# A change to a kernel

A Trainium2 kernel in Tile. Each change is traced through the code before it is run; then its result is given, and at the end why.

## The inputs

From the reference program:

~~~python
D_MODEL = 2048
BATCH = 1
SEQ = 256
DEPTH = 1
CHUNK = 64
Q_BLOCK = 128
SB_HEAD_DIM = 128
SB_WIDTH = D_MODEL // 4
SB_HEADS = SB_WIDTH // SB_HEAD_DIM
FOX_HEAD_DIM = 128
FOX_WIDTH = D_MODEL // 4
FOX_HEADS = FOX_WIDTH // FOX_HEAD_DIM
RWKV_HEAD_DIM = 64
RWKV_WIDTH = D_MODEL // 2
RWKV_HEADS = RWKV_WIDTH // RWKV_HEAD_DIM
DECAY_LORA = 64
AAA_LORA = 64
GATE_LORA = 160
RWKV_IN = 3 * RWKV_WIDTH + DECAY_LORA + AAA_LORA + GATE_LORA
N_BRANCHES = 3
N_IN = 3 * SB_WIDTH + 3 * FOX_WIDTH + FOX_HEADS + RWKV_IN + N_BRANCHES * D_MODEL
D_FF = 4 * D_MODEL
RMS_EPS = 1e-6
RWKV_GN_EPS = 64e-5
kernel_name = 'hybrid_sb_fox_rwkv7_block'
_drawn_inputs = setup_inputs
def setup_inputs(seed: int = 0) -> dict:
    key = jax.random.key(seed)
    ks = jax.random.split(key, 24)
    L, D = DEPTH, D_MODEL
    def nrm(k, shape, scale):
        return jax.random.normal(k, shape, jnp.float32) * scale
    return {
        'x': nrm(ks[0], (BATCH, SEQ, D), 1.0),
        'norm_mix_pre': 1.0 + nrm(ks[1], (L, D), 0.05),
        'norm_mix_post': 1.0 + nrm(ks[2], (L, D), 0.05),
        'norm_mlp_pre': 1.0 + nrm(ks[3], (L, D), 0.05),
        'norm_mlp_post': 1.0 + nrm(ks[4], (L, D), 0.05),
        'w_in': nrm(ks[5], (L, D, N_IN), D ** -0.5),
        'b_forget': 1.0 + nrm(ks[6], (L, FOX_HEADS), 0.5),
        'rwkv_mu': jax.random.uniform(ks[7], (L, RWKV_IN), jnp.float32),
        'rwkv_w0': nrm(ks[8], (L, RWKV_WIDTH), 0.5),
        'rwkv_w_up': nrm(ks[9], (L, DECAY_LORA, RWKV_WIDTH), 0.5 * DECAY_LORA ** -0.5),
        'rwkv_a0': nrm(ks[10], (L, RWKV_WIDTH), 0.1),
        'rwkv_a_up': nrm(ks[11], (L, AAA_LORA, RWKV_WIDTH), 0.5 * AAA_LORA ** -0.5),
        'rwkv_g_up': nrm(ks[12], (L, GATE_LORA, RWKV_WIDTH), GATE_LORA ** -0.5),
        'rwkv_k_k': 0.85 + nrm(ks[13], (L, RWKV_WIDTH), 0.05),
        'rwkv_k_a': 1.0 + nrm(ks[14], (L, RWKV_WIDTH), 0.05),
        'rwkv_r_k': nrm(ks[15], (L, RWKV_HEADS, RWKV_HEAD_DIM), 0.1),
        'rwkv_ln_w': 1.0 + nrm(ks[16], (L, RWKV_WIDTH), 0.05),
        'rwkv_ln_b': nrm(ks[17], (L, RWKV_WIDTH), 0.01),
        'w_branch_a': nrm(ks[18], (L, SB_WIDTH, D), SB_WIDTH ** -0.5),
        'w_branch_b': nrm(ks[19], (L, FOX_WIDTH, D), FOX_WIDTH ** -0.5),
        'w_branch_c': nrm(ks[20], (L, RWKV_WIDTH, D), RWKV_WIDTH ** -0.5),
        'w_out': nrm(ks[21], (L, D, D), D ** -0.5),
        'w_mlp_up': nrm(ks[22], (L, D, D_FF), D ** -0.5),
        'w_mlp_down': nrm(ks[23], (L, D_FF, D), D_FF ** -0.5),
    }
def setup_inputs(seed=0):
    import zlib
    import numpy as np
    out = dict(_drawn_inputs(seed))
    spreads = {}
    factors = {'rwkv_k_k': 52.361, 'rwkv_ln_w': 2.799, 'rwkv_ln_b': 25.048}
    for name, (base, spread) in spreads.items():
        noise = np.random.default_rng([zlib.crc32(name.encode()), seed]).standard_normal(out[name].shape)
        drawn = base * np.exp(spread * noise) if base else spread * noise
        out[name] = __import__('jax').numpy.asarray(drawn.astype(out[name].dtype))
    for name, factor in factors.items():
        out[name] = (out[name] * factor).astype(out[name].dtype)
    return out
~~~

## The kernel

This version passes the check below. Parts that the changes do not touch are left out, as marked.

~~~python
import math
from contextlib import ExitStack
import numpy as np
import concourse.bass as bass
import concourse.tile as tile
from concourse import mybir
from concourse._compat import with_exitstack
F32 = mybir.dt.float32
F32R = mybir.dt.float32r
AF = mybir.ActivationFunctionType
ALU = mybir.AluOpType
AX = mybir.AxisListType
PSUM = bass.MemoryType.PSUM
T = 256
D = 2048
KT = 16
AHEAD = 1
SETTLE = 2.6
US = 0.227
HALF = 1024
EPS = 1e-6
CE = -0.5 * math.exp(-0.5)
GN_EPS = 64e-5
ATT_SCALE = 128.0 ** -0.5
PC = {}
# ... lines 26 to 30 left out
NPAR = _c
MU_R, MU_K, MU_V, MU_X, MU_Y, MU_Z = 0, 8, 16, 24, 25, 26
CC = {}
# ... lines 34 to 38 left out
NCON = _c
@with_exitstack
def hybrid_block(ctx, tc, xt, x, gains, params, consts, lora, gup, wst, out):
    nc = tc.nc
    V, A, G, PE = nc.vector, nc.scalar, nc.gpsimd, nc.tensor
    cpool = ctx.enter_context(tc.tile_pool(name="cpool", bufs=1))
    wpool = ctx.enter_context(tc.tile_pool(name="wpool", bufs=1))
    pkpool = ctx.enter_context(tc.tile_pool(name="pkpool", bufs=1))
    tpool = ctx.enter_context(tc.tile_pool(name="tpool", bufs=1))
    pg = ctx.enter_context(tc.tile_pool(name="pg", bufs=1, space=PSUM))
    pm = ctx.enter_context(tc.tile_pool(name="pm", bufs=1, space=PSUM))
    uid = [0]
    def nm(s):
        uid[0] += 1
        return f"{s}_{uid[0]}"
    def gps():
        return pg.tile([128, 512], F32, tag="gps", name=nm("gps"), bufs=4)
    def mps():
        return pm.tile([128, 512], F32, tag="mps", name=nm("mps"), bufs=4)
    def pk():
        return pkpool.tile([128, 512], F32R, tag="pk", name=nm("pk"), bufs=24)
    def tmp(n=T):
        return tpool.tile([128, T], F32, tag="tmp", name=nm("tmp"), bufs=3)
    ident = cpool.tile([128, 128], F32, name="ident")
    par = cpool.tile([128, NPAR], F32, name="par")
    def C(name, r=slice(0, 128), lo=0, hi=None):
        c0, w = CC[name]
        if name == "ident":
            return ident[r, lo:w if hi is None else hi]
        return con[r, c0 - 128 + lo:c0 - 128 + (w if hi is None else hi)]
    def P(name, i=0, r=slice(0, 128)):
        return par[r, PC[name] + i:PC[name] + i + 1]
    done, at = {}, {}
    clock = [0.0]
    threads = []
    def mark(key, value=True):
        done[key], at[key] = value, clock[0]
    def start(gen):
        threads.append({"gen": gen, "need": None, "due": clock[0]})
    def step(th):
        if th["need"] is not None:
            if th["need"] not in at or clock[0] < at[th["need"]] + SETTLE:
                return False
            th["need"] = None
        if clock[0] < th["due"]:
            return False
        try:
            r = next(th["gen"])
        except StopIteration:
            threads.remove(th)
            return True
        if isinstance(r, str):
            th["need"] = r
        else:
            th["due"] = clock[0] + r
        return True
    def tick(us):
        clock[0] += us
        while any([step(th) for th in list(threads)]):
            pass
    def finish(key=None):
        while threads if key is None else key not in done:
            clock[0] += US
            tick(0.0)
    wpos = [0]
    order = []
    wq = []
    side = []
    def wraw(n=None):
        raw = wpool.tile([128, HALF], F32, tag="raw", name=nm("raw"), bufs=3)
        nc.sync.dma_start(out=raw, in_=wst[wpos[0] if n is None else n])
        wpos[0] = (wpos[0] if n is None else n) + 1
        return raw
    def wsplit(raw):
        hi = wpool.tile([128, HALF], F32R, tag="whi", name=nm("whi"), bufs=3)
        lo = wpool.tile([128, HALF], F32R, tag="wlo", name=nm("wlo"), bufs=3)
        A.activation(hi, raw, AF.Copy)
        V.tensor_tensor(lo, raw, hi.bitcast(F32), ALU.subtract)
        wq.append((hi, lo))
    def wnext():
        while len(wq) < 1 + AHEAD and (order or wpos[0] < wst.shape[0]):
            wsplit(wraw(order.pop(0) if order else None))
            if side:
                side.pop(0)()
        return wq.pop(0)
    def gemm(ps, hi, lo, pks, first, last, tick=lambda us: None):
        n = len(pks)
        for i in range(n - 1 if last else n):
            PE.matmul(ps, hi[:, i * 128:i * 128 + 128], pks[i], start=first and i == 0, stop=False)
            if i % 3 == 2:
                tick(3 * US)
        for i in range(n):
            PE.matmul(ps[:, 0:T], lo[:, i * 128:i * 128 + 128], pks[i][:, 0:T], start=False, stop=False)
            if i == 3:
                tick(4 * US)
        if last:
            PE.matmul(ps, hi[:, (n - 1) * 128:n * 128], pks[n - 1], start=False, stop=True)
        tick(4 * US)
    def unit(pks):
        ps = gps()
        for h in range(2):
            hi, lo = wnext()
            gemm(ps, hi, lo, pks[8 * h:8 * h + 8], h == 0, h == 1, tick)
        return ps
    def tok(pks, lag=1):
        ps = [gps(), gps()]
        n = len(pks)
        kept = []
        def prod(hl, k0, tt):
            for w, parts in ((hl[0], (0, T)), (hl[1], (0,))):
                for k in (k0, k0 + 1):
                    for part in parts:
                        c = part + tt * 128
                        PE.matmul(ps[tt], pks[k][:, c:c + 128], w[:, (k - k0) * 512:(k - k0) * 512 + 512],
                                  start=k == 0 and part == 0 and w is hl[0], stop=w is hl[1] and k == n - 1)
                    if k == k0 + 1 or w is hl[0]:
                        tick(2 * US)
        for k0 in range(0, n, 2):
            hl = wnext()
            if k0 >= n - 2 * lag:
                prod(hl, k0, 0)
                kept.append((hl, k0))
                continue
            for w, parts in ((hl[0], (0, T)), (hl[1], (0,))):
                for k in (k0, k0 + 1):
                    for tt in range(2):
                        for part in parts:
                            c = part + tt * 128
                            PE.matmul(ps[tt], pks[k][:, c:c + 128], w[:, (k - k0) * 512:(k - k0) * 512 + 512],
                                      start=k == 0 and part == 0 and w is hl[0], stop=False)
                        tick(len(parts) * US)
        yield ps[0]
        for hl, k0 in kept:
            prod(hl, k0, 1)
        yield ps[1]
    def evac(ps, dst):
        b = tmp()
        A.activation(b, ps[:, T:2 * T], AF.Copy)
        V.tensor_tensor(dst, ps[:, 0:T], b, ALU.add)
    def split(src, dst, scale=None):
        if scale is None:
            A.activation(dst[:, 0:T], src, AF.Copy)
            V.tensor_tensor(dst[:, T:], src, dst[:, 0:T].bitcast(F32), ALU.subtract)
        else:
            A.activation(dst[:, 0:T], src, AF.Copy, scale=scale)
            V.scalar_tensor_tensor(dst[:, T:], src, scale, dst[:, 0:T].bitcast(F32), ALU.mult, ALU.subtract)
    def rsqrt(y, m, t):
        A.activation(t, m, AF.Ln)
        A.activation(y, t, AF.Exp, scale=-0.5)
        V.tensor_tensor(t, y, y, ALU.mult)
        V.tensor_tensor(t, t, m, ALU.mult)
        V.tensor_scalar(t, t, -0.5, 1.5, ALU.mult, ALU.add)
        V.tensor_tensor(y, y, t, ALU.mult)
    p1 = ExitStack()
    written = ExitStack()
    written.enter_context(tc.manual_schedule(engines={mybir.EngineType.PE}))
    rp = p1.enter_context(tc.tile_pool(name="rp", bufs=1))
    con = rp.tile([128, NCON - 128], F32, name="con")
    def g1(w=T):
        return rp.tile([128, T], F32, tag="g1", name=nm("g1"), bufs=20)
    dum = cpool.tile([128, 1], F32, name="dum")
    G.memset(dum, 0.0)
    A.activation(dum, dum, AF.Tanh)
    X0 = rp.tile([128, KT, T], F32, tag="SC", name="x0", bufs=1)
    A6 = rp.tile([128, 6, T], F32, tag="b6", name="a6", bufs=1)
# ... lines 204 to 210 left out
    cst = cpool.tile([128, 4], F32, name="cst")
    for i, v in enumerate((CE, GN_EPS, -0.5)):
        G.memset(cst[:, i:i + 1], v)
    omu = cpool.tile([128, 27], F32, name="omu")
    wah = cpool.tile([128, 24], F32, name="wah")
    oka = cpool.tile([128, 8], F32, name="oka")
# ... lines 217 to 220 left out
    def xsplit(k):
        if k < 8:
            u = rp.tile([128, 512], F32R, tag="BK", name=nm("xpk"), bufs=8)
        elif k < 12:
            if k % 2 == 0:
                xt2.append(rp.tile([128, 2, 512], F32R, tag="XT", name=nm("xpk"), bufs=2))
            u = xt2[-1][:, k % 2, :]
        elif k == 12:
            u = rp.tile([128, 512], F32R, tag="At", name=nm("xpk"), bufs=2)
# ... lines 230 to 232 left out
        xpk.append(u)
    def first(n):
        wsplit(raws.pop(n) if n in raws else wraw(n))
        return wq.pop()
# ... lines 237 to 254 left out
    rstd = rp.tile([128, T], F32, tag="cs", name="rstd1", bufs=1)
# ... lines 256 to 264 left out
        ps = mps()
        for i in range(2):
            PE.matmul(ps[:, 0:T], C("ones"), A6[:, i, :], start=i == 0, stop=i == 1)
        ms, t = tmp(), tmp()
# ... lines 269 to 271 left out
    def normed(k):
        t = tmp()
        V.scalar_tensor_tensor(t, X0[:, k, :], P("g1", k), rstd, ALU.mult, ALU.mult)
        split(t, upk[k])
    qk = []
    for h in range(8):
        ps = qb[h] if h < 3 else unit(xpk)
# ... lines 279 to 287 left out
    side.extend(lambda k=k: normed(k) for k in range(10, KT))
    done["sbq"], done["sbk"] = qk[:4], qk[4:]
    def sb_mix():
        yield "sb"
        q, k, v = done["sbq"], done["sbk"], done["sbv"]
        B = rp.tile([128, 2, 4, 384], F32, tag="SC", name="sbt", bufs=1)
        z, t = B[:, 0], B[:, 1]
        m0 = rp.tile([128, 4, 384], F32, tag="b6", name="sbm", bufs=1)
        for h in range(4):
            ps = mps()
            PE.matmul(ps[:, 0:256], k[h][:, 0:128], q[h], start=True, stop=True)
            PE.matmul(ps[:, 256:384], k[h][:, 128:256], q[h][:, 128:256], start=True, stop=True)
            A.activation(z[:, h, :], ps[:, 0:384], AF.Copy, scale=ATT_SCALE)
        yield 2.0
        for hp in range(2):
            hs = slice(2 * hp, 2 * hp + 2)
            V.tensor_scalar(m0[:, hs], z[:, hs], 0.0, None, ALU.min)
            V.scalar_tensor_tensor(t[:, hs], m0[:, hs], 2.0, z[:, hs], ALU.mult, ALU.subtract)
            A.activation(t[:, hs], t[:, hs], AF.Exp)
            yield 3.0
        A.activation(t, t, AF.Ln, bias=1.0)
        for hp in range(2):
            hs = slice(2 * hp, 2 * hp + 2)
            V.tensor_tensor(t[:, hs], m0[:, hs], t[:, hs], ALU.subtract)
            V.tensor_tensor(z[:, hs], t[:, hs], z[:, hs], ALU.subtract)
            for h in (2 * hp, 2 * hp + 1):
                for c in (0, 256):
                    G.tensor_tensor(z[:, h, c:c + 128], z[:, h, c:c + 128], C("mst"), ALU.mult)
            yield 5.0 if hp == 0 else 8.0
        for hp in range(2):
            ps = mps()
            for i in range(2):
                h = 2 * hp + i
                PE.matmul(ps[:, i * 256:i * 256 + 256], C("trig"), z[:, h, 0:256], start=True, stop=False)
                PE.matmul(ps[:, i * 256 + 128:i * 256 + 256], C("ones"), z[:, h, 256:384], start=False, stop=True)
            V.tensor_tensor(m0[:, 2 * hp:2 * hp + 2, 0:256], ps.rearrange("p (a b) -> p a b", a=2),
                            t[:, 2 * hp:2 * hp + 2, 0:256], ALU.add)
            if hp == 0:
                yield 4.0
        ps = mps()
        PE.matmul(ps.rearrange("p (a b) -> p a b", a=4), C("trig"), z[:, :, 256:384], start=True, stop=True)
        V.tensor_tensor(m0[:, :, 256:384], ps.rearrange("p (a b) -> p a b", a=4), t[:, :, 256:384], ALU.add)
        yield 3.0
        for hp in range(2):
            hs = slice(2 * hp, 2 * hp + 2)
            A.activation(m0[:, hs], m0[:, hs], AF.Exp)
            for h in (2 * hp, 2 * hp + 1):
                for c in (0, 256):
                    G.tensor_tensor(m0[:, h, c:c + 128], m0[:, h, c:c + 128], C("mst"), ALU.mult)
            yield 2.0 if hp == 0 else 5.0
        out = []
        for h in range(4):
            ps = mps()
            PE.matmul(ps[:, 0:256], v[0][:, h * 128:h * 128 + 128], m0[:, h, 0:256], start=True, stop=False)
            PE.matmul(ps[:, 128:256], v[1][:, h * 128:h * 128 + 128], m0[:, h, 256:384], start=False, stop=True)
            y = pk()
            split(ps[:, 0:256], y)
            out.append(y)
            if h % 2:
                yield 2.5
        done["ya"] = out
    def fox_mix():
        yield "fox"
        q, k, v, f = done["foxq"], done["foxk"], done["foxv"], done["zz"]
        R = slice(32, 36)
        W = rp.tile([128, 16 * 256], F32, tag="SC", name="foxt", bufs=1)
        F6 = rp.tile([128, 6, T], F32, tag="b6", name="foxf", bufs=1)
# ... lines 355 to 362 left out
        A.activation(lf, lf, AF.Ln, bias=1.0)
# ... lines 364 to 367 left out
        ps = mps()
        for tt in range(2):
            PE.matmul(ps[:, tt * 4:tt * 4 + 4], lf[:, tt * 128:tt * 128 + 128], C("ident", R, 32, 36),
                      start=True, stop=True)
        sm = cpool.tile([128, 40], F32, name="foxsm")
        ct, mx, nm_, su, ri = (sm[:, 8 * i:8 * i + 8] for i in range(5))
# ... lines 374 to 426 left out
    def shift(ps, i, dst, n=128):
        b, t = tmp(), tmp()
        zp = rp.tile([128, T + 1], F32, tag="zp", name=nm("zp"), bufs=2)
        G.memset(zp[:, 0:1], 0.0)
        A.activation(b[0:n], ps[0:n, T:2 * T], AF.Copy)
        V.tensor_tensor(t[0:n], ps[0:n, 0:T], b[0:n], ALU.add)
        A.activation(zp[0:n, 1:T + 1], t[0:n], AF.Copy, scale=P("mu", i, slice(0, n)))
        V.scalar_tensor_tensor(dst, t[0:n], omu[0:n, i:i + 1], zp[0:n, 0:T], ALU.mult, ALU.add)
    yc = [None] * 8
    def rwkv_lora():
        yield "lora"
        xl, sy, zz = done["zx"], done["zy"], done["zz"]
        A.activation(xl[0:64], xl[0:64], AF.Tanh)
        for s in (sy, zz[0:32]):
            A.activation(s, s, AF.Tanh, scale=0.5)
            V.tensor_scalar(s, s, 0.5, 0.5, ALU.mult, ALU.add)
        yield 3.0
    def rwkv_half(hf):
        PR = range(4 * hf, 4 * hf + 4)
        xl, sy, sz = done["zx"], done["zy"], done["zz"]
        kn, kx = {}, {}
        B6 = rp.tile([128, 6, T], F32, tag="b6", name=nm("b6"), bufs=1)
        rin = [B6[:, i, :] for i in range(4)]
        lor = {}
        def lora_load(p):
            if p in PR:
                lor[p] = rp.tile([128, 128], F32, tag="lor", name=nm("lor"), bufs=2)
                nc.scalar.dma_start(out=lor[p], in_=lora[:, p * 128:p * 128 + 128])
# ... lines 455 to 461 left out
        for i2 in range(2):
# ... lines 463 to 466 left out
            sq.append(rp.tile([128, 2, T], F32, tag="At", name=nm("sq"), bufs=2))
            V.tensor_scalar(sq[i2], ps.rearrange("p (a b) -> p a b", a=2), 1e-24, None, ALU.max)
        for i2 in range(2):
            A.activation(B6[:, 2 * i2:2 * i2 + 2, :], sq[i2], AF.Ln, scale=float(2.0 ** 20))
        for i2 in range(2):
# ... lines 472 to 474 left out
        sc = B6[:, 4:6, :]
        for i2 in range(2):
# ... lines 477 to 484 left out
        SC = rp.tile([128, 32, 128], F32, tag="SC", name=nm("SC"), bufs=1)
        At, Bt, Kt, bon = {}, {}, {}, {}
        ecol = rp.tile([128, 4, 4], F32, tag="ecol", name=nm("ecol"), bufs=2)
        for i, p in enumerate(PR):
# ... lines 489 to 493 left out
            lw = rp.tile([128, T], F32, tag="lw", name=nm("lw"), bufs=1)
            c = rp.tile([128, T], F32, tag="cs", name=nm("cs"), bufs=1)
            th = rp.tile([128, T], F32, tag="tha", name=nm("tha"), bufs=1)
            em = rp.tile([128, T], F32, tag="em", name=nm("em"), bufs=1)
            ep = rp.tile([128, 4, 65], F32, tag="ep", name=nm("ep"), bufs=1)
# ... lines 499 to 511 left out
            kn[p] = rp.tile([128, T], F32, tag="kkr", name=nm("kkr"), bufs=1)
            V.scalar_tensor_tensor(kn[p], kx[p], P("kk", p), rin[i], ALU.mult, ALU.mult)
            V.scalar_tensor_tensor(th, th, 1.0, em, ALU.add, ALU.mult)
            At[p] = rp.tile([128, 4, 128], F32, tag="At", name=nm("At"), bufs=2)
            Bt[p] = rp.tile([128, 4, 128], F32, tag="BK", name=nm("Bt"), bufs=8)
# ... lines 517 to 545 left out
            Kt[p] = rp.tile([128, 4, 128], F32, tag="BK", name=nm("Kt"), bufs=8)
# ... lines 547 to 550 left out
        HC = (slice(0, 64), slice(64, 128))
        XT = []
        if hf:
            yield "gn0"
        for i2 in range(2):
# ... lines 556 to 560 left out
            X = rp.tile([128, 2, 4, 128], F32, tag="XT", name=nm("XT"), bufs=2)
# ... lines 562 to 564 left out
        U = rp.tile([64, 32, 32], F32, tag="b6", name=nm("U"), bufs=1)
        Ti = rp.tile([64, 32, 32], F32, tag="Ti", name=nm("Ti"), bufs=1)
        tp = rp.tile([64, T], F32, tag="kkr", name=nm("tp"), bufs=1)
# ... lines 568 to 581 left out
        TW = rp.tile([64, 32, 32], F32, tag="b6", name=nm("TW"), bufs=1)
        V.transpose(out=TW[0:32].rearrange("t l i -> t i l"), in_=Ti[0:32].rearrange("l t i -> l i t"))
# ... lines 584 to 588 left out
        ps = mps()
# ... lines 590 to 595 left out
        ps = mps()
        for j in range(32):
            PE.matmul(ps[32 * (j % 4):32 * (j % 4) + 32, j // 4 * 32:j // 4 * 32 + 32], TW[32:64, j, :],
                      SC[32:64, j, 32:64], start=True, stop=True)
        for g in range(4):
            A.activation(SC[0:32, g:32:4, 32:64], ps[32 * g:32 * g + 32, 0:256].rearrange("p (a b) -> p a b", a=8),
                         AF.Copy)
        yield 3.2
        PB = rp.tile([128, 4, 128], F32, tag="PB", name=nm("PB"), bufs=1)
        G.memset(PB, 0.0)
        y = {p: g1() for p in PR}
        def duo(ps, hc, d):
            return ps[hc, 128 * d:128 * d + 128].rearrange("p (a b) -> p a b", a=2)
        for c in range(4):
            ps = mps()
            if c:
                for h, hc in enumerate(HC):
                    for i, p in enumerate(PR):
                        PE.matmul(ps[hc, 64 * i:64 * i + 64], Bt[p][:, c, 0:64], PB[:, i, hc],
                                  start=i == 0, stop=False)
            for i in range(4):
                for h, hc in enumerate(HC):
                    PE.matmul(ps[hc, 64 * i:64 * i + 64], SC[64:128, i * 8 + h * 4 + c, 0:64],
                              XT[i // 2][64:128, i % 2, c, hc], start=c == 0 and i == 0, stop=i == 3)
            rhs = rp.tile([64, 4, 128], F32, tag="rh", name=nm("rh"), bufs=1)
            A.activation(rhs[:, :, HC[0]], ps[HC[0], 0:256].rearrange("p (a b) -> p a b", a=4), AF.Copy)
            V.tensor_copy(rhs[:, :, HC[1]], ps[HC[1], 0:256].rearrange("p (a b) -> p a b", a=4))
            yield 2.2
            ps = mps()
            for i in range(4):
                for h, hc in enumerate(HC):
                    PE.matmul(ps[hc, 64 * i:64 * i + 64], SC[0:64, i * 8 + h * 4 + c, 0:64], rhs[:, i, hc],
                              start=i == 0, stop=i == 3)
            for d in range(2):
                A.activation(XT[d][0:64, :, c, HC[0]], duo(ps, HC[0], d), AF.Copy)
                V.tensor_copy(XT[d][0:64, :, c, HC[1]], duo(ps, HC[1], d))
            yield 2.4
            psp, psy = mps() if c < 3 else None, mps()
            if c < 3:
                for i, p in enumerate(PR):
                    for h, hc in enumerate(HC):
                        PE.matmul(psp[hc, 64 * i:64 * i + 64], Kt[p][:, c, hc], XT[i // 2][:, i % 2, c, hc],
                                  start=i == 0, stop=i == 3)
            for i, p in enumerate(PR):
                for h, hc in enumerate(HC):
                    PE.matmul(psy[hc, 64 * i:64 * i + 64], XT[i // 2][:, i % 2, c, hc], SC[:, i * 8 + h * 4 + c, 64:128],
                              start=i == 0, stop=c == 0 and i == 3)
            if c:
                for i, p in enumerate(PR):
                    PE.matmul(psy[:, 64 * i:64 * i + 64], PB[:, i, :], Bt[p][:, c, 64:128], start=False, stop=i == 3)
            if c < 3:
                for h, hc in enumerate(HC):
                    s, e = PB[hc, :, hc], ecol[hc, :, c:c + 1].to_broadcast([64, 4, 64])
                    q = psp[hc, 0:256].rearrange("p (a b) -> p a b", a=4)
# ... lines 650 to 652 left out
                    else:
                        V.tensor_tensor(s, q, e, ALU.mult)
            for i, p in enumerate(PR):
                A.activation(y[p][:, c * 64:c * 64 + 64], psy[:, 64 * i:64 * i + 64], AF.Copy)
            yield 2.8
        start(gate_norm(hf, y, bon, sy, sz))
    def gate_norm(hf, y, bon, sy, sz):
        PR = range(4 * hf, 4 * hf + 4)
        gqs = {}
        def gup_load(p):
            if p in PR:
                gqs[p] = gq = rp.tile([128, 2, 128], F32, tag="gup", name=nm("gup"), bufs=2)
                G.memset(gq[:, 1, :], 0.0)
                nc.scalar.dma_start(out=gq[:, 0, :], in_=gup[0:128, 128 * p:128 * p + 128])
                nc.scalar.dma_start(out=gq[0:32, 1, :], in_=gup[128:160, 128 * p:128 * p + 128])
        gup_load(PR[0])
        for i2 in range(2):
            B4 = rp.tile([128, 4, T], F32, tag="XT", name=nm("gn"), bufs=2)
            B2 = rp.tile([128, 4, T], F32, tag="XT", name=nm("gn"), bufs=2)
            var, ri, sc = B4[:, 0:2, :], B4[:, 2:4, :], B2[:, 0:2, :]
            for i in range(2):
                A.activation(sc[:, i, :], y[PR[2 * i2 + i]], AF.Square)
            yield 2.4
            ps = mps()
            for i in range(2):
                PE.matmul(ps[:, i * T:i * T + T], C("bones"), sc[:, i, :], start=True, stop=True)
            A.activation(var, ps.rearrange("p (a b) -> p a b", a=2), AF.Identity, scale=1.0 / 64, bias=cst[:, 1:2])
            yield 1.5
            rsqrt(ri, var, sc)
            yield 6.0
            for i in range(2):
                p = PR[2 * i2 + i]
                V.tensor_tensor(y[p], y[p], ri[:, i, :], ALU.mult)
                A.activation(y[p], y[p], AF.Identity, scale=P("lnw", p), bias=P("lnb", p))
                V.tensor_tensor(y[p], y[p], bon[p], ALU.add)
                gup_load(p + 1)
                gq = gqs[p]
                ps = mps()
                PE.matmul(ps[:, 0:T], gq[:, 0, :], sy, start=True, stop=False)
                PE.matmul(ps[:, 0:T], gq[:, 1, :], sz, start=False, stop=True)
                V.tensor_tensor(y[p], ps[:, 0:T], y[p], ALU.mult)
                yc[p] = y[p]
                yield 2.5
        mark(f"gn{hf}")
    def mixers():
        yield from sb_mix()
        yield from fox_mix()
        yield from rwkv_lora()
        for hf in range(2):
            yield from rwkv_half(hf)
    start(mixers())
    def vtok():
        vs = []
        for ps in tok(upk):
            v = rp.tile([128, 512], F32, tag="BK", name=nm("vtok"), bufs=8)
            A.activation(v, ps, AF.Copy)
            vs.append(v)
        return vs
    g0 = 16 + 8 + 6 + 16 + 8 + 48
    order.extend(range(wpos[0], 24))
    order.extend((28, 29))
    order.extend(range(30, 54))
    order.extend(range(24, 28))
    order.extend(range(54, g0))
    for g in range(4):
        order.extend(range(g0 + 20 * g, g0 + 20 * g + 20))
    c0 = g0 + 80
    for g in (0, 2):
        for i in (0, 8):
            order.extend(c0 + 12 * (g + j) + k for j in range(2) for k in (range(8) if i == 0 else range(8, 12)))
    def low_rank(i):
        nme, n = (("zx", 128), ("zy", 128), ("zz", 36))[i]
        ps = unit(upk)
        z = rp.tile([128, T], F32, name=nme)
        if n < 128:
            G.memset(z, 0.0)
        shift(ps, MU_X + i, z[0:n], n)
        done[nme] = z
    done["sbv"] = vtok()
    mark("sb")
    low_rank(2)
    for s in ("q", "k"):
        lst = []
        for h in range(4):
            ps = unit(upk)
            t = g1()
            evac(ps, t)
            lst.append(t)
        done["fox" + s] = lst
    done["foxv"] = vtok()
    mark("fox")
    low_rank(0)
    low_rank(1)
    mark("lora")
    for hf in range(2):
        for s, mo in (("k", MU_K), ("r", MU_R), ("v", MU_V)):
            for p in range(4 * hf, 4 * hf + 4):
                ps = unit(upk)
                d = g1()
                shift(ps, mo + p, d)
                mark(f"{s}{p}", d)
    finish("yb")
    ya, yb = done["ya"], done["yb"]
    def gate(spare=False):
        ths = []
        for ps in tok(upk):
            if spare:
                th = [g1(), g1()]
            else:
                t = rp.tile([128, 512], F32, tag="th", name=nm("th"), bufs=3)
                th = [t[:, 0:T], t[:, T:]]
            if spare:
                for i in range(2):
                    A.activation(th[i], ps[:, i * T:i * T + T], AF.Tanh, scale=0.5)
            else:
                A.activation(t, ps, AF.Tanh, scale=0.5)
                th = [t]
            ths.append(th)
        return ths
    def branch(ys, ths, m, first):
        for tt, ps in enumerate(tok(ys)):
            n = 512 // len(ths[tt])
            for i, th in enumerate(ths[tt]):
                cs = slice(i * n, i * n + n)
                if first:
                    V.scalar_tensor_tensor(m[:, tt, cs], th, 1.0, ps[:, cs], ALU.add, ALU.mult)
                else:
                    V.scalar_tensor_tensor(th, th, 1.0, ps[:, cs], ALU.add, ALU.mult)
                    V.tensor_tensor(m[:, tt, cs], m[:, tt, cs], th, ALU.add)
    ms = []
    for g in range(4):
        m = rp.tile([128, 2, 512], F32, tag="m", name=nm("m"), bufs=4)
        branch(ya, gate(), m, True)
        branch(yb, gate(), m, False)
        ms.append(m)
    thc = [gate(), gate(True)]
    finish()
    ycp = []
    for p in range(8):
        y = pk()
        split(yc[p], y)
        ycp.append(y)
    mpk = []
    def turn(g):
        for j in range(4):
            ps = mps()
            for tt in range(2):
                PE.transpose(ps[:, tt * 128:tt * 128 + 128], ms[g][:, tt, j * 128:j * 128 + 128], C("ident"))
            u = pk()
            split(ps[:, 0:T], u, 0.5)
            mpk.append(u)
    branch(ycp, thc[0], ms[0], False)
    branch(ycp, thc[1], ms[1], False)
    thc = [gate(), gate(True)]
    turn(0)
    branch(ycp, thc[0], ms[2], False)
    turn(1)
    branch(ycp, thc[1], ms[3], False)
    turn(2)
    turn(3)
    written.close()
    p1.close()
    p2 = ctx.enter_context(tc.tile_pool(name="p2", bufs=1))
    def fm():
        return p2.tile([128, 7, 128], F32R, tag="fm", name=nm("fm"), bufs=16)
    def gain(n, tiles):
        t = [a.bitcast(F32) for a in tiles]
        return t, [lambda g=g: nc.sync.dma_start(out=t[g], in_=gains[n:n + 1, 512 * g:512 * g + 512]
                                                 .to_broadcast([128, 512])) for g in range(4)]
    def rstd_of(ss, eps, sums):
        if sums is None:
            sums = cpool.tile([128, 1], F32, name=nm("ssum"))
            V.tensor_reduce(sums, ss[:, 0:3], AX.X, ALU.add)
            V.tensor_scalar(sums, sums, 1.0 / D, eps, ALU.mult, ALU.add)
            return sums
        r = cpool.tile([128, 1], F32, name=nm("rs"))
        G.tensor_scalar(r, ss[:, 3:4], 1.0 / D, sums, ALU.mult, ALU.add)
        G.tensor_tensor(r, r, cst[:, 2:3], ALU.pow)
        return r
    g2, loads = gain(0, [fm().rearrange("p a b -> p (a b)")[:, 0:512] for _ in range(4)])
    x1 = [p2.tile([128, D], F32, tag="x1", name=nm("x1"), bufs=2) for _ in range(2)]
    for c in range(0, D, 512):
        for tt in range(2):
            loads.append(lambda tt=tt, c=c: nc.sync.dma_start(out=x1[tt][:, c:c + 512],
                                                              in_=x[tt * 128:tt * 128 + 128, c:c + 512]))
    side.extend(loads)
    mg = [p2.tile([128, D], F32, tag="y", name=nm("mg"), bufs=2) for _ in range(2)]
    def junk():
        return p2.tile([128, 512], F32, tag="junk", name=nm("junk"), bufs=2)
    def add_mixed(tt, c, w):
        V.scalar_tensor_tensor(x1[tt][:, c:c + w], mg[tt][:, c:c + w], r2[tt], x1[tt][:, c:c + w], ALU.mult, ALU.add)
    r2, sum2 = [], []
    ss2 = cpool.tile([128, 2, 4], F32, name="ss2")
    for g in range(4):
        gs = slice(512 * g, 512 * g + 512)
        for tt, ps in enumerate(tok(mpk, 4 if g == 3 else 1)):
            def gained():
                V.tensor_tensor(mg[tt][:, gs], ps, g2[g], ALU.mult)
            A.activation(junk(), ps, AF.Square, accum_out=ss2[:, tt, g:g + 1])
            if g < 3:
                gained()
# ... lines 854 to 860 left out
                    add_mixed(0, c, 512)
            else:
                pend = gained
    upk2 = []
    ss3 = cpool.tile([128, 2, 4], F32, name="ss3")
    trs = []
    def turned(k2, tt):
        for i in range(2):
            PE.transpose(trs[k2 // 2][:, i * T + tt * 128:i * T + tt * 128 + 128],
                         x1[tt][:, (k2 + i) * 128:(k2 + i) * 128 + 128], C("ident"))
    for k2 in range(0, KT, 2):
        while len(trs) < min(k2 // 2 + 4, 8):
            trs.append(mps())
            turned(2 * len(trs) - 2, 0)
        if k2 == 8:
            pend()
        add_mixed(1, 128 * k2, 256)
        turned(k2, 1)
        for i in range(2):
            u = pk()
            split(trs[k2 // 2][:, i * T:i * T + T], u, P("g3", k2 + i))
            upk2.append(u)
    AF_ = {1: 0, 2: 1, 4: 2, 7: 3, 5: 4, 6: 5, 3: 6}
# ... lines 884 to 900 left out
    def braw(q, c0, d, n):
        i, j = int(n[0]) - 1, int(n[1]) - 1
        u = base + 64 * q + 32 + 8 * (c0 // 512 + j) + 2 * d
        raw = p2.tile([128, HALF], F32, tag="raw2", name=nm("raw"), bufs=6)
        nc.sync.dma_start(out=raw.rearrange("p (r c) -> p r c", r=2),
                          in_=wst[u:u + 2, :, 512 * i:512 * i + 512].rearrange("r p c -> p r c"))
        return raw
    def parts(raw):
        wsplit(raw)
        return wq.pop()
    assert len(wq) == wpos[0] - base == AHEAD
    eps4, sum4 = [], []
    ss4 = cpool.tile([128, 2, 4], F32, name="ss4")
    ys = []
    hid, fmh, fml = {}, {}, {}
    def up(q, j):
        ps = [None]
        def run(hl, half):
            if half == 0:
                ps[0] = gps()
            gemm(ps[0], hl[0], hl[1], upk2[8 * half:8 * half + 8], half == 0, half == 1)
            if half:
                posts.append(post)
        def post():
# ... lines 925 to 935 left out
            if q == 0 and j in (8, 9):
                e = cpool.tile([128, 2], F32, name=nm("eps4"))
# ... lines 938 to 943 left out
    def forms(q, m):
        h = hid.pop((q, m))
        s = p2.tile([128, 4, 128], F32, tag="sfm", name=nm("sfm"), bufs=1)
        V.tensor_tensor(s[:, 0:2], h[:, 0:4:2], h[:, 3:4].to_broadcast([128, 2, 128]), ALU.subtract)
        V.tensor_tensor(s[:, 2], h[:, 0], s[:, 1], ALU.add)
        V.tensor_tensor(s[:, 3], s[:, 2], h[:, 1], ALU.subtract)
        hi, lo = fm(), fm()
        A.activation(hi[:, 0:3], h[:, 0:3], AF.Copy)
        A.activation(hi[:, 3:7], s, AF.Copy)
        V.tensor_tensor(lo[:, 0:3], h[:, 0:3], hi[:, 0:3].bitcast(F32), ALU.subtract)
        V.tensor_tensor(lo[:, 3:7], s, hi[:, 3:7].bitcast(F32), ALU.subtract)
        fmh[m], fml[m] = hi, lo
    def down(q, sb):
        Q, R, vx = {}, {}, {}
        c0 = 1024 * sb
        y11, y12 = ys[0][:, c0:c0 + 512], ys[0][:, c0 + 512:c0 + 1024]
        y21, y22 = ys[1][:, c0:c0 + 512], ys[1][:, c0 + 512:c0 + 1024]
        def add(a, b):
            V.tensor_tensor(R[a], R[a], R[b], ALU.add)
        def dma_add(a, b):
            G.dma_start(out=R[a], in_=R[b], accum_op=ALU.add)
# ... lines 965 to 987 left out
        def run(f, d, hl):
            if d == 0:
                Q[f] = gps() if f in (3, 7, 1) else mps()
            for i in range(2):
                a, b = fmh[2 * d + i][:, AF_[f], :], fml[2 * d + i][:, AF_[f], :]
                w, wl = (x[:, 512 * i:512 * i + 512] for x in hl)
                PE.matmul(Q[f], a, w, start=d == 0 and i == 0, stop=False)
                PE.matmul(Q[f], b, w, start=False, stop=False)
                PE.matmul(Q[f], a, wl, start=False, stop=d == 3 and i == 1)
            if d == 3:
                posts.append(lambda: post(f))
        def acc(y, p, op=ALU.add):
            V.tensor_tensor(y, y, p, op)
        def first(y, p, op=ALU.add):
            if q == 0:
                A.activation(y, p, AF.Copy, scale=1.0 if op == ALU.add else -1.0)
            else:
                acc(y, p, op)
# ... lines 1006 to 1025 left out
        def item(f, d):
            return (lambda: prep(f, d), lambda hl: run(f, d, hl))
# ... lines 1028 to 1033 left out
    ys.extend(p2.tile([128, D], F32, tag="y", name=nm("y"), bufs=2) for _ in range(2))
    hp = {}
    def split3(m):
        h = hid.pop((3, m))
        for i in range(2):
            t = fm().rearrange("p a b -> p (a b)")[:, 0:512]
            src = h[:, 0:4:3] if i == 0 else h[:, 1:3]
            hi = t[:, 0:T].rearrange("p (s t) -> p s t", s=2)
            A.activation(hi, src, AF.Copy)
            V.tensor_tensor(t[:, T:].rearrange("p (s t) -> p s t", s=2), src, hi.bitcast(F32), ALU.subtract)
            hp[2 * m + i] = t
    def later(f):
        return (None, lambda _: posts.append(f))
    def first3():
        wpos[0] = base + 3 * 64 + 32
        for _ in range(1 + AHEAD):
            wsplit(wraw())
# ... lines 1051 to 1068 left out
    for g in range(4):
        gs = slice(512 * g, 512 * g + 512)
        for tt, ps in enumerate(tok(hp, 3 if g == 3 else 1)):
# ... lines 1072 to 1074 left out
            def gained():
                V.tensor_tensor(yv, yv, g4[g], ALU.mult)
# ... lines 1077 to 1080 left out
            else:
                r4 = rstd_of(ss4[:, tt, :], None, sum4[tt])
                gained()
                for c in range(0, D, 512):
                    cs = slice(c, c + 512)
                    V.scalar_tensor_tensor(x1[tt][:, cs], ys[tt][:, cs], r4, x1[tt][:, cs], ALU.mult, ALU.add)
                    nc.sync.dma_start(out=out[tt * 128:tt * 128 + 128, cs], in_=x1[tt][:, cs])
def _cols(w, c0, n=128):
    b = w[:, c0:c0 + n]
    k = b.shape[0] // 128
    b = b.reshape(k, 128, n).transpose(1, 0, 2).reshape(128, k * n)
    return [b[:, i:i + HALF] for i in range(0, k * n, HALF)]
def _stream(w_in, wa, wb, wc, wo, wu, wd):
    o = []
    def tcols(w, c0):
        for r in range(0, w.shape[0], 256):
            o.extend(_cols(w[r:r + 256], c0, 512))
    def cols(w, c0):
        o.extend(_cols(w, c0))
    for base in (0, 1536):
# ... lines 1101 to 1112 left out
        for c0 in (4100, 3076, 5124):
# ... lines 1114 to 1133 left out
    same = (i[:, None] // 64 == i[None, :] // 64)
# ... lines 1135 to 1148 left out
    def col(v):
        return np.ascontiguousarray(v.reshape(-1, 128).T)
# ... lines 1151 to 1177 left out
def kernel(**inputs):
# ... lines 1179 to 1182 left out
    for name, a in _arrays(inputs).items():
        a = np.ascontiguousarray(a)
        arrays[f"in_{name}_dram"] = a
        args.append(nc.dram_tensor(f"in_{name}_dram", a.shape, mybir.dt.from_np(a.dtype),
                                   kind="ExternalInput").ap())
    args.append(nc.dram_tensor("out_0_dram", (T, D), F32, kind="ExternalOutput").ap())
# ... lines 1189 to 1194 left out
~~~

## The check

Each version is built for the chip and then run in the instruction-level simulator with its race detector on. The run must end, and the outputs must be finite and agree with the reference within bounds. A version can fail by a data race, a semaphore race, a deadlock, NaN or inf, wrong values, a read of memory that it has not written, or a refusal by the build. The simulator fills memory that was never written with NaN and refuses most reads of bytes that still belong to an earlier tile. Tile gives a tile its slot at its first write; tiles of one tag take their slots in the order in which the code first writes them, while other ready work may be reordered; a deadlock over slots is found when the kernel is built.

## Change 1, to the kernel above

~~~diff
--- before.py
+++ after.py
@@ -125,15 +125,14 @@
         n = len(pks)
         for i in range(n - 1 if last else n):
             PE.matmul(ps, hi[:, i * 128:i * 128 + 128], pks[i], start=first and i == 0, stop=False)
-            if i % 3 == 2:
-                tick(3 * US)
+            if i % 2:
+                tick(2 * US)
         for i in range(n):
             PE.matmul(ps[:, 0:T], lo[:, i * 128:i * 128 + 128], pks[i][:, 0:T], start=False, stop=False)
-            if i == 3:
-                tick(4 * US)
+            if i % 4 == 3:
+                tick(2 * US)
         if last:
             PE.matmul(ps, hi[:, (n - 1) * 128:n * 128], pks[n - 1], start=False, stop=True)
-        tick(4 * US)
     def unit(pks):
         ps = gps()
         for h in range(2):
@@ -620,7 +619,7 @@
             rhs = rp.tile([64, 4, 128], F32, tag="rh", name=nm("rh"), bufs=1)
             A.activation(rhs[:, :, HC[0]], ps[HC[0], 0:256].rearrange("p (a b) -> p a b", a=4), AF.Copy)
             V.tensor_copy(rhs[:, :, HC[1]], ps[HC[1], 0:256].rearrange("p (a b) -> p a b", a=4))
-            yield 2.2
+            yield 2.0
             ps = mps()
             for i in range(4):
                 for h, hc in enumerate(HC):
@@ -629,7 +628,7 @@
             for d in range(2):
                 A.activation(XT[d][0:64, :, c, HC[0]], duo(ps, HC[0], d), AF.Copy)
                 V.tensor_copy(XT[d][0:64, :, c, HC[1]], duo(ps, HC[1], d))
-            yield 2.4
+            yield 2.2
             psp, psy = mps() if c < 3 else None, mps()
             if c < 3:
                 for i, p in enumerate(PR):
@@ -654,7 +653,7 @@
                         V.tensor_tensor(s, q, e, ALU.mult)
             for i, p in enumerate(PR):
                 A.activation(y[p][:, c * 64:c * 64 + 64], psy[:, 64 * i:64 * i + 64], AF.Copy)
-            yield 2.8
+            yield 2.6
         start(gate_norm(hf, y, bon, sy, sz))
     def gate_norm(hf, y, bon, sy, sz):
         PR = range(4 * hf, 4 * hf + 4)
@@ -666,33 +665,34 @@
                 nc.scalar.dma_start(out=gq[:, 0, :], in_=gup[0:128, 128 * p:128 * p + 128])
                 nc.scalar.dma_start(out=gq[0:32, 1, :], in_=gup[128:160, 128 * p:128 * p + 128])
         gup_load(PR[0])
+        var = rp.tile([128, 4, T], F32, tag="XT", name=nm("gn"), bufs=2)
+        ri = rp.tile([128, 4, T], F32, tag="XT", name=nm("gn"), bufs=2)
+        sc = rp.tile([128, 4, T], F32, tag="Ti", name=nm("gn"), bufs=1)
+        for i, p in enumerate(PR):
+            A.activation(sc[:, i, :], y[p], AF.Square)
+            if i % 2:
+                yield 1.6
         for i2 in range(2):
-            B4 = rp.tile([128, 4, T], F32, tag="XT", name=nm("gn"), bufs=2)
-            B2 = rp.tile([128, 4, T], F32, tag="XT", name=nm("gn"), bufs=2)
-            var, ri, sc = B4[:, 0:2, :], B4[:, 2:4, :], B2[:, 0:2, :]
+            ps = mps()
             for i in range(2):
-                A.activation(sc[:, i, :], y[PR[2 * i2 + i]], AF.Square)
-            yield 2.4
-            ps = mps()
-            for i in range(2):
-                PE.matmul(ps[:, i * T:i * T + T], C("bones"), sc[:, i, :], start=True, stop=True)
-            A.activation(var, ps.rearrange("p (a b) -> p a b", a=2), AF.Identity, scale=1.0 / 64, bias=cst[:, 1:2])
-            yield 1.5
-            rsqrt(ri, var, sc)
-            yield 6.0
-            for i in range(2):
-                p = PR[2 * i2 + i]
-                V.tensor_tensor(y[p], y[p], ri[:, i, :], ALU.mult)
-                A.activation(y[p], y[p], AF.Identity, scale=P("lnw", p), bias=P("lnb", p))
-                V.tensor_tensor(y[p], y[p], bon[p], ALU.add)
-                gup_load(p + 1)
-                gq = gqs[p]
-                ps = mps()
-                PE.matmul(ps[:, 0:T], gq[:, 0, :], sy, start=True, stop=False)
-                PE.matmul(ps[:, 0:T], gq[:, 1, :], sz, start=False, stop=True)
-                V.tensor_tensor(y[p], ps[:, 0:T], y[p], ALU.mult)
-                yc[p] = y[p]
-                yield 2.5
+                PE.matmul(ps[:, i * T:i * T + T], C("bones"), sc[:, 2 * i2 + i, :], start=True, stop=True)
+            A.activation(var[:, 2 * i2:2 * i2 + 2], ps.rearrange("p (a b) -> p a b", a=2), AF.Identity, scale=1.0 / 64,
+                         bias=cst[:, 1:2])
+        yield 2.0
+        rsqrt(ri, var, sc)
+        yield 7.5
+        for i, p in enumerate(PR):
+            V.tensor_tensor(y[p], y[p], ri[:, i, :], ALU.mult)
+            A.activation(y[p], y[p], AF.Identity, scale=P("lnw", p), bias=P("lnb", p))
+            V.tensor_tensor(y[p], y[p], bon[p], ALU.add)
+            gup_load(p + 1)
+            gq = gqs[p]
+            ps = mps()
+            PE.matmul(ps[:, 0:T], gq[:, 0, :], sy, start=True, stop=False)
+            PE.matmul(ps[:, 0:T], gq[:, 1, :], sz, start=False, stop=True)
+            V.tensor_tensor(y[p], ps[:, 0:T], y[p], ALU.mult)
+            yc[p] = y[p]
+            yield 2.0
         mark(f"gn{hf}")
     def mixers():
         yield from sb_mix()
@@ -717,9 +717,8 @@
     for g in range(4):
         order.extend(range(g0 + 20 * g, g0 + 20 * g + 20))
     c0 = g0 + 80
-    for g in (0, 2):
-        for i in (0, 8):
-            order.extend(c0 + 12 * (g + j) + k for j in range(2) for k in (range(8) if i == 0 else range(8, 12)))
+    for lo, hi in ((0, 8), (8, 12)):
+        order.extend(c0 + 12 * g + k for g in range(4) for k in range(lo, hi))
     def low_rank(i):
         nme, n = (("zx", 128), ("zy", 128), ("zz", 36))[i]
         ps = unit(upk)
@@ -753,64 +752,62 @@
                 mark(f"{s}{p}", d)
     finish("yb")
     ya, yb = done["ya"], done["yb"]
-    def gate(spare=False):
+    def gate(where="th"):
         ths = []
         for ps in tok(upk):
-            if spare:
+            if where == "g1":
                 th = [g1(), g1()]
             else:
-                t = rp.tile([128, 512], F32, tag="th", name=nm("th"), bufs=3)
-                th = [t[:, 0:T], t[:, T:]]
-            if spare:
-                for i in range(2):
-                    A.activation(th[i], ps[:, i * T:i * T + T], AF.Tanh, scale=0.5)
-            else:
-                A.activation(t, ps, AF.Tanh, scale=0.5)
-                th = [t]
+                th = [rp.tile([128, 512], F32, tag=where, name=nm("th"), bufs=3 if where == "th" else 8)]
+            n = 512 // len(th)
+            for i, t in enumerate(th):
+                A.activation(t, ps[:, i * n:i * n + n], AF.Tanh, scale=0.5)
             ths.append(th)
         return ths
-    def branch(ys, ths, m, first):
+    def branch(ys, ths, m, first, out=None):
         for tt, ps in enumerate(tok(ys)):
             n = 512 // len(ths[tt])
             for i, th in enumerate(ths[tt]):
                 cs = slice(i * n, i * n + n)
                 if first:
-                    V.scalar_tensor_tensor(m[:, tt, cs], th, 1.0, ps[:, cs], ALU.add, ALU.mult)
+                    V.scalar_tensor_tensor(m[tt][:, cs], th, 1.0, ps[:, cs], ALU.add, ALU.mult)
                 else:
                     V.scalar_tensor_tensor(th, th, 1.0, ps[:, cs], ALU.add, ALU.mult)
-                    V.tensor_tensor(m[:, tt, cs], m[:, tt, cs], th, ALU.add)
+                    V.tensor_tensor((out or m)[tt][:, cs], m[tt][:, cs], th, ALU.add)
     ms = []
     for g in range(4):
         m = rp.tile([128, 2, 512], F32, tag="m", name=nm("m"), bufs=4)
+        m = [m[:, 0], m[:, 1]]
         branch(ya, gate(), m, True)
         branch(yb, gate(), m, False)
         ms.append(m)
-    thc = [gate(), gate(True)]
+    thc = [gate(), gate("g1"), gate("BK"), gate("BK")]
     finish()
     ycp = []
     for p in range(8):
         y = pk()
         split(yc[p], y)
         ycp.append(y)
-    mpk = []
-    def turn(g):
-        for j in range(4):
-            ps = mps()
-            for tt in range(2):
-                PE.transpose(ps[:, tt * 128:tt * 128 + 128], ms[g][:, tt, j * 128:j * 128 + 128], C("ident"))
-            u = pk()
-            split(ps[:, 0:T], u, 0.5)
-            mpk.append(u)
-    branch(ycp, thc[0], ms[0], False)
-    branch(ycp, thc[1], ms[1], False)
-    thc = [gate(), gate(True)]
-    turn(0)
-    branch(ycp, thc[0], ms[2], False)
-    turn(1)
-    branch(ycp, thc[1], ms[3], False)
-    turn(2)
-    turn(3)
-    written.close()
+    mpk = [None] * KT
+    def turns():
+        for g in range(4):
+            yield f"m{g}"
+            for j in range(4):
+                ps = mps()
+                for tt in range(2):
+                    PE.transpose(ps[:, tt * 128:tt * 128 + 128], ms[g][tt][:, j * 128:j * 128 + 128], C("ident"))
+                u = pk()
+                split(ps[:, 0:T], u, 0.5)
+                mpk[4 * g + j] = u
+    start(turns())
+    for g in range(4):
+        if g < 3:
+            branch(ycp, thc[g], ms[g], False)
+        else:
+            m = [pk().bitcast(F32) for _ in range(2)]
+            branch(ycp, thc[g], ms[g], False, m)
+            ms[g] = m
+        mark(f"m{g}")
     p1.close()
     p2 = ctx.enter_context(tc.tile_pool(name="p2", bufs=1))
     def fm():
@@ -845,6 +842,9 @@
     ss2 = cpool.tile([128, 2, 4], F32, name="ss2")
     for g in range(4):
         gs = slice(512 * g, 512 * g + 512)
+        if g == 3:
+            assert not threads
+            written.close()
         for tt, ps in enumerate(tok(mpk, 4 if g == 3 else 1)):
             def gained():
                 V.tensor_tensor(mg[tt][:, gs], ps, g2[g], ALU.mult)
~~~

### Trace

1. The hunks, in order.
- `gemm` ticks: 2 US after each odd `i`, 2 US after lo products 3 and 7, and no closing tick.
- The chunk-loop yields in `rwkv_half` drop by 0.2.
- `gate_norm`: one batch over the four `p` of a half, with `var`, `ri` in tag XT (2 slots) and `sc` in tag Ti (1 slot).
- `order` for branch c: all gate pieces first, then all value pieces.
- `gate(where)` may write tags th, g1 or BK. `branch` takes separate per-half APs and an optional `out`.
- Four gates run before `finish()`. The transposes become thread `turns()`, and group 3 of the merge goes to two `pk` tiles.
- `written.close()` moves from before `p1.close()` to `g == 3` of the output product.

2. Clock of the new `gemm`. Half 0 ticks at i = 1, 3, 5, 7 (8 US) plus 4 US, giving 12. The last half ticks at i = 1, 3, 5 (6 US) plus 4, giving 10. A unit is therefore 22 US = 5.0 against 28 US = 6.4 before. Threads are emitted later relative to main's units. Can a `g1` slot then be wanted by main while its last reader sits behind a blocked PE stream? Tag g1 has 20 slots; counting main's tiles alone, fox q/k takes 8, half 0's k/r/v takes 12, half 1's k/r reuses fox's 8, and v4 is the first to need a half-0 slot. From `mark("lora")` to v4 is 20 units, about 100 us of clock. From `mark("fox")` to k4 is 2 + 12 units, about 70. Printed yields of `sb_mix` sum to about 40, and sb to fox is 9 units plus a 21.8 us `tok`, about 67, so fox starts at its own mark. The yields of `fox_mix` and the head of `rwkv_half` are partly left out. The printed numbers leave slack, though the margin there cannot be closed exactly.

3. `gate_norm` storage. `sc` is [128,4,256] F32, 4096 bytes per partition; `Ti` is [64,32,32] F32, also 4096. `var` and `ri` are 4096 each, like X at 2*4*128*4. No tag grows. Does half 1 claim XT or Ti while `gate_norm(0)` still holds them? Half 1 runs `yield "gn0"` before its XT and Ti tiles, and `mark(f"gn{hf}")` follows the last read of `ri`; `sc` is last touched in `rsqrt`. Half 0's own XT tiles are last read by `psy` at c = 3, before `start(gate_norm(...))`. That closes the ordering.

4. Values in `gate_norm`. The squares fill sc[:, 0..3] before `yield 2.0`; for i2 = 0 the products read sc 0 and 1, for i2 = 1 they read 2 and 3. Each `ps` bank gets two complete groups at columns 0 to 255 and 256 to 511, both with start. The Trainium skill's PSUM page says a first matmul clears bits and not data, so the second start leaves the first result alone. `var` is fully written before `rsqrt(ri, var, sc)`, and `ri[:, i, :]` matches the i-th `p`. For `gup`, p+1 is loaded while p is read; p+2 is requested only after p's two matmuls are emitted, so two slots suffice.

5. Weight order. Each gate has n = 16, hence 8 `wnext` calls, and four gates take c0+12g+0..7. Each c branch has n = 8, hence 4 calls, taking c0+12g+8..11. The call order in the code is four gates, then four branches, the same as the new list. The last index is c0+47, so `wpos` ends at c0+48 as it did before.

6. BK during `thc`. The gates for groups 2 and 3 write four BK tiles of 2 KiB before `finish()`. Half 1's four Bt and four Kt fill all 8 slots. Could the gate's activation wait for Bt readers that come later in PE's written order? A `tok` over 16 is 8 rounds of 12 US, 21.8 us. Between v7 and the first BK gate come four groups of two gates (43.6) and two n = 4 branches (10.9), 218 us, plus two more gates, about 262 us in all. Half 1's chunks take 4 * 6.8 = 27 and gate norm about 21. Both halves' heads are partly unseen, so whether the chain stays under 262 and the Bt/Kt readers are emitted before is not settled here. The th tag holds two of three slots; g1 holds 8 results plus 4, and half 1's four `bon` tiles, 16 of 20.

7. `pk` slots, 24. `upk` is taken as 16 (its allocation is left out), with ya and yb 8. All `upk` reads are now emitted before `ycp`, so `ycp` takes ya/yb's 8 and the sixteen others fall free. By group 3's writes: ycp 8 + mpk 12 + m 2 = 22. The last four mpk would make 26, but `ycp` has had its last read in group 3's branch, so 18 are live. No slot cycle exists.

8. Thread `turns`. `mark("m0")` plus 2.6 falls in branch 1, whose length is 48 US = 10.9; m1 falls in branch 2 and m2 in branch 3. So every transpose of an rp tile `ms[0..2]` is emitted before `p1.close()`. m3 becomes due after `p1.close()`; what does that turn read? `ms[3]` lies in `pkpool`, `C("ident")` returns `ident` from cpool, and `mps` and `pk` are outside p1. Nothing from rp is touched.

9. Is mpk[12..15] set before `tok(mpk)` indexes it? 2.6 / 0.227 = 11.5, so the turn fires at the twelfth US, the end of k0 = 0. Its four j run without a yield, the generator ends and is removed. k = 12 is reached six rounds later, with no None. At g == 3 `assert not threads` holds.

10. Legality. `pk().bitcast(F32)` gives [128,512] F32, written by a vector `tensor_tensor` and read as F32 by the transpose with the F32 identity; `hi.bitcast(F32)` on a whole tile is already used. `(out or m)` gets a list or None, so its truth is plain. `m[:, 0]` is [128,512], and `[:, cs]` works on it. In group 3 both `th` and the old `m` are written before the new tile reads them, and the single slice covers all 512 columns.

11. Later manual order. For g = 0..2, PE now follows code order. Each `tok` takes two of four gps banks; their readers are `A.activation(junk(), ...)` and `gained()`, and `gained()` depends on `g2[g]`. Side loads go one per `wnext`, so all four gains are queued within group 0's eight calls. No PE work written after `p1.close()` is needed to release them. The p2 tiles wait only for rp readers already emitted.

12. Weighing: no certain fault appears. The riskiest new access is the BK gate write before `finish()`, which the 262 us count between v7 and it leaves open. Next is the post-close turn, covered by `m = [pk().bitcast(F32) ...]`. The residual doubt is the slower thread clock of step 2, where a slot cycle would show as a deadlock. The forecast is a pass.

Verdict before the run: it passes the check (chance of passing: 82 in 100).

### Result

The version passed the check. It also gave the right result on a Trainium2 chip.

## Why change 1 passed

A near version deadlocked:

~~~text
DeadlockException: Deadlock detected!
Tile raw_1721_8921 (needed by I-8922, InstDMACopy from kernel.py::909) is waiting for a slot of tag 'raw2' of pool 'p2' (bufs=6); all of that tag's slots are held by raw_1670_8708, raw_1671_8710, raw_1678_8730, raw_1689_8779, raw_1711_8887, raw_1712_8889.
Tile whi_1452_7621 (needed by I-7623, InstActivation from kernel.py::119) is waiting for a slot of tag 'whi' of pool 'wpool' (bufs=3); all of that tag's slots are held by whi_1443_7579, whi_1446_7597, whi_1449_7609.
[cut]
~~~

From that version to this one:

~~~diff
--- before.py
+++ after.py
@@ -74,5 +74,4 @@
     def mark(key, value=True):
         done[key], at[key] = value, clock[0]
-        print('mark', key, round(clock[0],1))
     def start(gen):
         threads.append({"gen": gen, "need": None, "due": clock[0]})
@@ -86,8 +85,6 @@
         try:
             r = next(th["gen"])
-            print('  step', th['gen'].gi_yieldfrom.__name__ if th['gen'].gi_yieldfrom else th['gen'].__name__, (th['gen'].gi_yieldfrom or th['gen']).gi_frame.f_lineno, round(clock[0],1), r)
         except StopIteration:
             threads.remove(th)
-            print('thread end', round(clock[0],1))
             return True
         if isinstance(r, str):
@@ -101,5 +98,4 @@
             pass
     def finish(key=None):
-        print('finish', key, round(clock[0],1), len(threads))
         while threads if key is None else key not in done:
             clock[0] += US
@@ -847,4 +843,7 @@
     for g in range(4):
         gs = slice(512 * g, 512 * g + 512)
+        if g == 3:
+            assert not threads
+            written.close()
         for tt, ps in enumerate(tok(mpk, 4 if g == 3 else 1)):
             def gained():
@@ -863,7 +862,4 @@
             else:
                 pend = gained
-    assert not threads
-    print('closed', clock[0])
-    written.close()
     upk2 = []
     ss3 = cpool.tile([128, 2, 4], F32, name="ss3")
~~~

The tight place is `tok(mpk, 4 if g == 3 else 1)`. With n = 16 and lag 4, the pairs at k0 = 8, 10, 12 and 14 are all kept: `prod(hl, k0, 0)` is emitted for all four before any `prod(hl, k0, 1)`. Tags `whi` and `wlo` have `bufs=3`. If PE must follow written order, pair 14 needs a slot that only a second-half product of pair 8 can free, and that product stands behind pair 14's first half. `if g == 3: ... written.close()` ends the manual order first. Tile may then run ready second-half products, which go to the other bank `ps[1]`, ahead of that blocked work.

The near version closed only after the g loop. Its message has `whi_1452_7621` waiting while `whi_1443_7579`, `whi_1446_7597` and `whi_1449_7609` hold all three slots. `wsplit(wraw())` draws three names per piece, so these are four consecutive pieces, likely the four kept pairs. The `raw2` wait is likely downstream; the message is cut. The other differing lines are prints and the same assert at another place. The rule comes from the code, the slot rules of the check and the message. The kernel before the change closed `written` ahead of `p1.close()`, so this product was already free.

The trace in hindsight. The forecast was right. Step 11 came nearest: it limits the written PE order to "For g = 0..2", where lag 1 keeps one pair. It then weighs gps banks, gains and the p2 tiles, and never sets lag 4's four kept pairs against three `whi` slots, so the real risk stayed open. Step 12 ranks the BK write riskiest instead. Step 2 rests on left-out yields, and its `g1` tally leaves out `y = {p: g1() for p in PR}`, four more tiles per half. Step 6 leans on unseen half heads, and step 7 on the left-out `upk` allocation. The pass settles the slot-cycle doubt of steps 2 and 6 for this schedule.

To carry over. When a change moves the end of a manually ordered PE region, count for each product now inside it how many weight pairs stay live until its second pass, and compare that with the `bufs` of their tag.
